# A change to a kernel

A Trainium2 kernel in raw Bass. Each change is traced through the code before it is run; then its result is given, and at the end why.

## The inputs

From the reference program:

~~~python
D_MODEL = 1024
BATCH = 1
SEQ = 256
DEPTH = 1
RET_HEADS = 8
RET_HEAD_DIM = 128
RET_WIDTH = RET_HEADS * RET_HEAD_DIM
RET_CHUNK = 128
ROPE_BASE = 10000.0
GN_EPS = 1e-5
POOL_WINDOWS = (2, 4, 8, 16)
POOL_GROUPS = len(POOL_WINDOWS)
POOL_WIDTH = D_MODEL
POOL_GROUP = POOL_WIDTH // POOL_GROUPS
N_BRANCHES = 2
IN_WIDTH = 4 * RET_WIDTH + POOL_WIDTH + N_BRANCHES * D_MODEL
N_EXPERTS = 32
TOP_K = 4
D_FF = D_MODEL
SWIGLU_ALPHA = 1.702
SWIGLU_LIMIT = 7.0
EXPERT_BLOCK = 128
PLE_DIM = 256
RMS_EPS = 1e-6
kernel_name = "hybrid_retention_pool_moe_block"
_drawn_inputs = setup_inputs
def setup_inputs(seed: int = 0) -> dict:
    key = jax.random.key(seed)
    ks = jax.random.split(key, 24)
    f32 = jnp.float32
    nrm = lambda k, shape, scale: jax.random.normal(k, shape, f32) * scale
    L = DEPTH
    return {
        "x": nrm(ks[0], (BATCH, SEQ, D_MODEL), 1.0),
        "p": nrm(ks[1], (DEPTH, BATCH, SEQ, PLE_DIM), 1.0),
        "positions": jnp.broadcast_to(jnp.arange(SEQ, dtype=jnp.int32)[None], (BATCH, SEQ)),
        "g_mix_norm": 1.0 + nrm(ks[2], (L, D_MODEL), 0.05),
        "w_in": nrm(ks[3], (L, D_MODEL, IN_WIDTH), D_MODEL ** -0.5),
        "g_ret_norm": 1.0 + nrm(ks[4], (L, RET_WIDTH), 0.05),
        "w_pool": nrm(ks[5], (L, POOL_GROUPS, POOL_GROUP, POOL_GROUP), POOL_GROUP ** -0.5),
        "pool_scale": 1.0 + nrm(ks[6], (L, POOL_WIDTH), 0.05),
        "w_branch": nrm(ks[7], (L, N_BRANCHES, RET_WIDTH, D_MODEL), RET_WIDTH ** -0.5),
        "w_out": nrm(ks[8], (L, D_MODEL, D_MODEL), D_MODEL ** -0.5),
        "g_ffn_norm": 1.0 + nrm(ks[9], (L, D_MODEL), 0.05),
        "w_router": nrm(ks[10], (L, D_MODEL, N_EXPERTS), D_MODEL ** -0.5),
        "b_router": nrm(ks[11], (L, N_EXPERTS), 0.01),
        "w_gate_up": nrm(ks[12], (L, N_EXPERTS, D_MODEL, 2 * D_FF), D_MODEL ** -0.5),
        "b_gate_up": nrm(ks[13], (L, N_EXPERTS, 2 * D_FF), 0.01),
        "w_down": nrm(ks[14], (L, N_EXPERTS, D_FF, D_MODEL), D_FF ** -0.5),
        "b_down": nrm(ks[15], (L, N_EXPERTS, D_MODEL), 0.01),
        "g_ple_norm": 1.0 + nrm(ks[16], (L, D_MODEL), 0.05),
        "w_ple_gate": nrm(ks[17], (L, D_MODEL, D_MODEL), D_MODEL ** -0.5),
        "w_ple_proj": nrm(ks[18], (L, PLE_DIM, D_MODEL), PLE_DIM ** -0.5),
        "g_final": 1.0 + nrm(ks[19], (D_MODEL,), 0.05),
    }
def setup_inputs(seed=0):
    import zlib
    import numpy as np
    out = dict(_drawn_inputs(seed))
    spreads = {}
    factors = {'b_gate_up': 8.0, 'b_down': 8.0, 'g_ple_norm': 7.371}
    for name, (base, spread) in spreads.items():
        noise = np.random.default_rng([zlib.crc32(name.encode()), seed]).standard_normal(out[name].shape)
        drawn = base * np.exp(spread * noise) if base else spread * noise
        out[name] = __import__('jax').numpy.asarray(drawn.astype(out[name].dtype))
    for name, factor in factors.items():
        out[name] = (out[name] * factor).astype(out[name].dtype)
    return out
~~~

## The kernel

This version passes the check below. Parts that the changes do not touch are left out, as marked.

~~~python
from contextlib import ExitStack
import concourse.bass as bass
from concourse import mybir
F32 = mybir.dt.float32
F32R = mybir.dt.float32r
I32 = mybir.dt.int32
ALU = mybir.AluOpType
ACT = mybir.ActivationFunctionType
AX = mybir.AxisListType
P = 128
SEQ, D = 256, 1024
TILES = SEQ // P
KD = D // P
HEADS = 8
N_EXPERTS, TOP_K = 32, 4
# ... lines 16 to 24 left out
SLOTS, SLOT = 12, 2048
N = 512
COLUMN_BLOCKS = [0, 1, 2, 3, 4, 5, 8, 9, 6, 7, 10, 11, 12, 13]
POOL_AFTER = 12
MIXER_SLOTS = 6
POOL_CHUNK = 2 * POOL_AFTER
BRANCH, OUT = len(COLUMN_BLOCKS), len(COLUMN_BLOCKS) + 4
MIXER_BLOCKS = OUT + 2
MIXER_CHUNKS = 2 * MIXER_BLOCKS + 1
PARTS = 4
# ... lines 35 to 50 stand in the diff
def ahead(block):
    return min(PARTS * (block + 1) + PIECES, PARTS * MIXER_BLOCKS)
IDENT, INVF = 0, P
EARLY = INVF + 64
TRI = EARLY
ONES = TRI + P
# ... lines 57 to 61 left out
POOLM = EYE + N_EXPERTS
# ... lines 63 to 67 left out
        self.gathered = sem(tag + "_gathered")
        self.hg_ready = sem(tag + "_hg_ready")
        self.sel_ready = sem(tag + "_sel_ready")
        self.gate_ready = sem(tag + "_gate_ready")
        self.up_read = sem(tag + "_up_read")
# ... lines 73 to 75 left out
        self.actT_ready = sem(tag + "_actT_ready")
        self.os_ready = sem(tag + "_os_ready")
        self.sw_ready = sem(tag + "_sw_ready")
        self.swt_done = sem(tag + "_swt_done")
        self.st_ready = sem(tag + "_st_ready")
        self.scattered = sem(tag + "_scattered")
        self.acc_done = sem(tag + "_acc_done")
        self.chunk_used = sem(tag + "_chunk_used")
        self.pair_done = sem(tag + "_pair_done")
        self.order = sem(tag + "_order")
        self.loaded = [sem(f"{tag}_loaded{i}") for i in range(BIGS)]
class Count:
    def __init__(self):
        self.n, self.base = 0, 0
    def enter(self, turns_before, per_turn):
        self.start, self.per_turn, self.before = self.n, per_turn, self.n
        self.base, self.n = turns_before * per_turn, self.n
# ... lines 93 to 97 left out
def build(nc, t):
    ctx = ExitStack()
    with ctx:
        def sem(name):
            return ctx.enter_context(nc.semaphore(name))
        def sb(name, shape, over=None, before=0):
            views = []
            if over:
                with ExitStack() as freed:
                    if before:
                        freed.enter_context(nc.sbuf_tensor(name + "_before", [P, before], F32))
# ... lines 109 to 115 stand in the diff
        hT, over_hT = sb("hT", transposed, (("over_hT", transposed),))
        B = [sb(f"B{i}", [P, 2048], ((f"over_B{i}", transposed),)) for i in range(9)]
        over_B2, over_B3, over_B4, over_B5 = (B[i][1] for i in (2, 3, 4, 5))
        B = [buffers[0] for buffers in B]
# ... lines 120 to 129 left out
        ps = ctx.enter_context(nc.psum_tensor("ps", [P, 8, N], F32))
        ident = const[:, IDENT:IDENT + P]
        tri = const[:, TRI:TRI + P]
        ones = const[:, ONES:ONES + P]
# ... lines 134 to 160 left out
        gate, up, sig = B[0][:, D:2 * D], B[1][:, 0:D], B[1][:, D:2 * D]
# ... lines 162 to 164 left out
        actT = B[2][:, 0:D].rearrange("p (k s) -> p k s", k=KD)
        slot_rows = B[2][:, D:2 * D]
        scatterT = B[3][:, 0:SEQ]
        onehot, weighted = (B[3][:, i:i + SEQ].rearrange("p (t s) -> p t s", t=TILES) for i in (256, 512))
        p_in = B[3][:, 768:1280].rearrange("p (t n) -> p t n", t=TILES)
        pT = B[3][:, 1280:1792].rearrange("p (c s) -> p c s", c=2)
        EP = N_EXPERTS + 2
        at = [0]
# ... lines 173 to 175 left out
        combT = piece(SEQ)[0:N_EXPERTS, :]
        rank = piece(TILES * EP).rearrange("p (t e) -> p t e", t=TILES)
        comb = piece(TILES * EP).rearrange("p (t e) -> p t e", t=TILES)
# ... lines 179 to 181 left out
        mask = piece(TILES * N_EXPERTS).rearrange("p (t e) -> p t e", t=TILES)
# ... lines 183 to 185 left out
        count_f = piece(N_EXPERTS)[0:1, :]
# ... lines 187 to 193 left out
        ple = rows(B[7])
        b_down = B[8][0:N_EXPERTS, 0:D]
# ... lines 196 to 206 left out
        vec_order = sem("vec_order")
        extra_loaded = [sem(f"extra_loaded{i}") for i in range(EXTRAS)]
        mixer_loaded = [sem(f"mixer_loaded{i}") for i in range(MIXER_SLOTS)]
        hi_ready, lo_ready = sem("hi_ready"), sem("lo_ready")
# ... lines 211 to 216 left out
        hT_first, logitT_psum, logitT_ready = map(sem, ("hT_first", "logitT_psum", "logitT_ready"))
# ... lines 218 to 228 left out
        mask_ready, comb_ready, route_psum, route_ready = map(sem, ("mask_ready", "comb_ready", "route_psum", "route_ready"))
        bias_psum, bias_read, ple_read = map(sem, ("bias_psum", "bias_read", "ple_read"))
        pT_psum, pT_ready, ple_psum = sem("pT_psum"), sem("pT_ready"), sem("ple_psum")
        gate_sig, out_ready = sem("gate_sig"), sem("out_ready")
        first = ExpertSemaphores(sem, "first")
        more = ExpertSemaphores(sem, "more")
        used, loaded = first.chunk_used, first.loaded
        fine_loaded = mixer_loaded + [sem(f"fine_loaded{i}") for i in range(MIXER_SLOTS, SLOTS)]
        block = ctx.enter_context(nc.Block())
        def two_banks(b):
# ... lines 239 to 245 stand in the diff
            dve_blocks = [0, 1, 2, 3, 8, 9]
            if j in dve_blocks:
# ... lines 248 to 310 stand in the diff
            with eng.If(top_count > BLOCK):
                if before:
                    eng.wait_ge(*before)
                with eng.Fori(0, N_EXPERTS) as e:
                    for half in range(2):
                        low = (1 + 2 * half) * BLOCK
                        n_tokens = eng.value_load(counts[0:1, bass.ds(e, 1)], min_val=0, max_val=SEQ)
                        with eng.If(n_tokens > low):
                            body(2 * e + half, e, low)
                            eng.sem_inc(left_body[name], 1)
# ... lines 321 to 326 left out
        def _(sp):
# ... lines 328 to 357 left out
            for half in range(2):
                for n in range(2):
                    load(chunk, w_out[:, 4 * half:4 * half + 4, n * N:(n + 1) * N], 4)
                    chunk += 1
# ... lines 362 to 389 stand in the diff
            sp.wait_ge(piece_used, PARTS * (BRANCH + 3))
            load_fine(12)
# ... lines 392 to 431 stand in the diff
                    sp.sem_inc(more.loaded[s], 32)
            sp.wait_ge(route_ready, 1)
            more_pairs("sp", sp, body, skipped, before=(used, ALL_USED))
            w_gate = t["w_ple_gate"][0].rearrange("(k p) n -> p k n", p=P)
# ... lines 436 to 444 stand in the diff
                sp.dma_start(t["y"][0, i * P:(i + 1) * P, :], result[:, i, :]).then_inc(stored, 16)
            sp.wait_ge(stored, 16 * TILES)
        @block.tensor
        def _(pe):
            def mm(out, lhsT, rhs, start, stop):
                return pe.matmul(out, lhsT, rhs, start=start, stop=stop, skip_group_check=True)
            def transpose_bank(src, bank, j, done):
# ... lines 452 to 456 left out
                last.then_inc(done, 1)
            def transpose16(src, done, free=None):
                for j in range(KD // 2):
                    if free:
                        semaphore, value, per_bank = free
                        pe.wait_ge(semaphore, value + per_bank * j)
# ... lines 463 to 475 stand in the diff
                    if ready:
                        pe.wait_ge(*ready(part))
                    pe.wait_ge(lo_ready, PARTS * block + part + 1)
                    products(PARTS * block + part, part, 0, parts, n_bank)
                    products(PARTS * block + part, part, 1, parts, n_bank).then_inc(piece_used, 1)
            def project_by_tile(block, parts, n_bank, first_done):
                for part in range(PARTS):
                    pe.wait_ge(lo_ready, PARTS * block + part + 1)
                    last = products(PARTS * block + part, part, 0, parts, n_bank)
                last.then_inc(first_done, 1)
                for part in range(PARTS):
                    products(PARTS * block + part, part, 1, parts, n_bank).then_inc(piece_used, 1)
            def up_bias(s, pair, banks=range(4)):
                pe.wait_ge(s.sel_ready, pair + 1)
                for n in banks:
                    mm(ps[:, n, :], sel[0:2 * N_EXPERTS, :], bias_all[:, n * N:(n + 1) * N], True, False)
# ... lines 492 to 641 left out
            def gather(s, pair):
# ... lines 643 to 650 left out
                last.then_inc(s.gathered, 1)
            def both(s, pair, weights, lhsT, c, width, bank, frees):
                for n in range(width // N):
                    for h in range(2):
                        last = mm(ps[h * BLOCK:(h + 1) * BLOCK, bank + n, :], lhsT[:, c, h * BLOCK:(h + 1) * BLOCK],
                                  weights(s, pair, h, c)[:, n * N:(n + 1) * N], width == D and c == 0, c == KD - 1)
# ... lines 657 to 771 stand in the diff
                pe.wait_ge(first.acc_done, 4 * PAIRS)
# ... lines 773 to 785 stand in the diff
            pe.wait_ge(x_ready, 2 * TILES + 4)
# ... lines 787 to 791 left out
        def _(pool):
            own = [0]
            def step(ins):
                own[0] += 1
                ins.then_inc(mean_square, 1)
                pool.wait_ge(mean_square, own[0])
# ... lines 798 to 813 left out
        def _(act_eng):
            e = act_eng
            e.dma_start(const[:, 0:EARLY], t["const"][:, 0:EARLY]).then_inc(early_loaded, 16)
            split = [0]
            def split_hi(end):
                for p in range(split[0], end):
                    if p % 2 == 0:
# ... lines 821 to 827 stand in the diff
                    if c % 2 == 0:
                        e.wait_ge(psum, n + c // 2 + 1)
                    nc.scalar.activation(parts[0][:, c, :], ps[:, bank + c // 2, (c % 2) * SEQ:(c % 2 + 1) * SEQ], ACT.Copy,
                                         scale=vecs[:, g + c:g + c + 1]).then_inc(done, 1)
# ... lines 832 to 925 left out
            def sigmoid(s, pair):
                e.wait_ge(s.gate_ready, pair + 1)
                nc.scalar.activation(sig, gate, ACT.Sigmoid, scale=ALPHA).then_inc(s.sig_ready, 1)
# ... lines 929 to 956 stand in the diff
                read_actT(more, j)
                read_down(more, j)
                e.wait_ge(more.pair_done, j + 1)
# ... lines 960 to 963 left out
            e.wait_ge(used, ALL_USED)
# ... lines 965 to 999 left out
        def _(dve):
# ... lines 1001 to 1003 left out
            def step(ins, s=None):
                s = s or order[0]
                c = counts_of.setdefault(id(s), Count())
                ins.then_inc(s, 1)
                c.n += 1
                dve.wait_ge(s, c.value())
            def own(s):
                return counts_of.setdefault(id(s), Count())
# ... lines 1012 to 1018 left out
            def post(ins, s):
                counts_of.setdefault(id(s), Count()).n += 1
                ins.then_inc(s, 1)
            split = [0]
# ... lines 1023 to 1030 stand in the diff
                    if c % 2 == 0:
                        dve.wait_ge(high, n + c + 2)
                    post(ve.scalar_tensor_tensor(parts[1][:, c, :], ps[:, bank + c // 2, (c % 2) * SEQ:(c % 2 + 1) * SEQ],
# ... lines 1034 to 1100 left out
            def select_bias(s, experts):
                for h, e in enumerate(experts):
                    (step if h else post)(ve.tensor_scalar(sel[0:2 * N_EXPERTS, h * BLOCK:(h + 1) * BLOCK], ones[0:2 * N_EXPERTS, 0:BLOCK],
                                                           const[0:2 * N_EXPERTS, bass.ds(e + EYE, 1)], None, ALU.mult),
                                          s.sel_ready if h else order[0])
# ... lines 1106 to 1182 left out
            def softmax():
                dve.wait_ge(exp_ready, TILES)
                step(ve.tensor_tensor(expo, expo, mask, ALU.mult))
                step(ve.tensor_reduce(tot, expo, AX.X, ALU.add))
                step(ve.reciprocal(tot, tot))
# ... lines 1188 to 1195 stand in the diff
            def make_onehot(s, experts, lows=(0, 0)):
                for h, (e, low) in enumerate(zip(experts, lows)):
                    for i in range(TILES):
                        last = h == 1 and i == TILES - 1
                        (step if last else post)(ve.tensor_scalar(onehot[:, i, h * BLOCK:(h + 1) * BLOCK],
                                                                  const[:, IOTA + low:IOTA + low + BLOCK],
                                                                  rank[:, i, bass.ds(e, 1)], None, ALU.is_equal),
                                                 s.onehot_ready if last else order[0])
            def make_weighted(s, experts, lows=(0, 0)):
                for h, (e, low) in enumerate(zip(experts, lows)):
                    for i in range(TILES):
                        last = h == 1 and i == TILES - 1
                        step(ve.tensor_scalar(weighted[:, i, h * BLOCK:(h + 1) * BLOCK],
                                              const[:, IOTA + low:IOTA + low + BLOCK],
                                              rank[:, i, bass.ds(e, 1)], comb[:, i, bass.ds(e, 1)],
                                              ALU.is_equal, ALU.mult), s.sw_ready if last else None)
            def read_gather(s, pair):
                dve.wait_ge(s.gathered, pair + 1)
                for b in range(2):
# ... lines 1215 to 1221 stand in the diff
                step(ve.scalar_tensor_tensor(up, up, 1.0, gate, ALU.add, ALU.mult))
                dve.wait_ge(s.sig_ready, pair + 1)
                for half in range(2):
                    columns = slice(half * N, (half + 1) * N)
# ... lines 1226 to 1285 stand in the diff
                for s, n in more_turn.items():
                    own(s).n, own(s).base = 0, j * n
# ... lines 1288 to 1295 left out
                dve.sem_inc(more.pair_done, 1)
# ... lines 1297 to 1349 left out
        at = POOLM + 3 * P * i
# ... lines 1351 to 1367 left out
~~~

## The check

Each version is built for the chip and then run in the instruction-level simulator with its race detector on. The run must end, and the outputs must be finite and agree with the reference within bounds. A version can fail by a data race, a semaphore race, a deadlock, NaN or inf, wrong values, a read of memory that it has not written, or a refusal by the build. The simulator fills memory that was never written with NaN and refuses most reads of bytes that still belong to an earlier tile.

## Change 1, to the kernel above

~~~diff
--- before.py
+++ after.py
@@ -35,16 +35,17 @@
 PIECE = 2 * N
 PIECES = 6
 PAIRS = N_EXPERTS // 2
-EMBED_PAIR, REST_PAIR = PAIRS // 4, PAIRS // 2
 BIG = 2 * SLOT
-FINE_UP, FINE = 2 * KD, 3 * KD
-BIG_UP, PER_PAIR = KD, KD + KD // 2
+FINE = 2 * KD
+BIG_UP, PER_TURN = KD, KD + KD // 2
 RING = (0, 1, 2, 4, 5, 3)
 BIGS = len(RING)
 FINE_RING = (0, 1, 2, 3, 4, 5, 8, 9, 10, 11, 6, 7)
-EXTRAS = 6
-ALL_USED = FINE + (PAIRS - 1) * PER_PAIR
+EXTRAS = FINE - SLOTS
+ALL_USED = FINE + (PAIRS - 1) * PER_TURN + KD // 2
+EMBED_TURN, ROUTE_TURN, BIAS_TURN = 5, 8, 11
 PLE_BLOCK = MIXER_BLOCKS
+PLE_RAW = (10, 11, 6, 7)
 def chunk_of(piece):
     c = piece // 2
     return c + (c >= POOL_CHUNK)
@@ -109,7 +110,8 @@
                     for n, part in over:
                         views.append(freed.enter_context(nc.sbuf_tensor(n, part, F32R)))
             return [ctx.enter_context(nc.sbuf_tensor(name, shape, F32))] + views
-        ring, w_split = sb("ring", [P, SLOTS, SLOT], (("w_split", [P, PIECES, 2, PIECE]),), MIXER_SLOTS * SLOT)
+        pieces = [P, PIECES, 2, PIECE]
+        ring, w_tail, w_split = sb("ring", [P, SLOTS, SLOT], (("w_tail", pieces), ("w_split", pieces)))
         x, = sb("x", [P, TILES, D])
         transposed = [P, KD, SEQ]
         xn, over_xn = sb("xn", [P, TILES, D], (("over_xn", transposed),))
@@ -239,7 +241,7 @@
             return ps[:, b:b + 2, :].rearrange("p b n -> p (b n)")
         def bank_cols(b, n=KD):
             return ps[:, b, :].rearrange("p (k s) -> p k s", k=n)
-        SUM_BANKS = (6, 7, 4, 5)
+        SUM_BANKS = (4, 5, 6, 7)
         def across(ap, n):
             return ap.unsqueeze(2).to_broadcast([P, ap.shape[1], n])
         def block_read(j):
@@ -248,63 +250,61 @@
                 return read_dve, 2 * (dve_blocks.index(j) + 1)
             act_blocks = [4, 5, 6, 7, 10, 11, 12, 13]
             return read_act, 2 * (act_blocks.index(j) + 1)
-        extra_places = (B[2][:, :], B[1][:, :], hT[:, :, :].rearrange("p k s -> p (k s)"), B[5][:, :], B[7][:, :], B[6][:, :])
+        extra_places = (B[2][:, :], B[7][:, :], B[6][:, :], B[1][:, :])
         def is_fine(s, pair):
             return s is first and isinstance(pair, int) and pair == 0
-        def fine_unit(f):
-            if f < SLOTS:
-                return FINE_RING[f]
-            return FINE_RING[f - SLOTS] if f >= SLOTS + EXTRAS else None
+        def is_last_down(s, pair):
+            return s is first and isinstance(pair, int) and pair == PAIRS - 1
         def fine_slot(f):
-            return extra_places[f - SLOTS] if fine_unit(f) is None else ring[:, fine_unit(f), :]
+            return extra_places[f - SLOTS] if f >= SLOTS else ring[:, FINE_RING[f], :]
         def fine_signal(f):
-            return extra_loaded[f - SLOTS] if fine_unit(f) is None else fine_loaded[fine_unit(f)]
+            return extra_loaded[f - SLOTS] if f >= SLOTS else fine_loaded[FINE_RING[f]]
         def big_slot(q):
             at = RING[q % BIGS]
             return ring[:, 2 * at:2 * at + 2, :].rearrange("p a n -> p (a n)")
+        def down_chunk(s, pair, h, c):
+            return (0 if is_last_down(s, pair) else BIG_UP) + 2 * (c // 4) + h
         def up_weights(s, pair, h, c):
             if is_fine(s, pair):
                 return fine_slot(2 * c + h)
             return big_slot(2 * (c // 2) + h)[:, (c % 2) * SLOT:(c % 2 + 1) * SLOT]
         def down_weights(s, pair, h, c):
-            if is_fine(s, pair):
-                return fine_slot(FINE_UP + 2 * (c // 2) + h)[:, (c % 2) * D:(c % 2 + 1) * D]
-            return big_slot(BIG_UP + 2 * (c // 4) + h)[:, (c % 4) * D:(c % 4 + 1) * D]
-        def blocks_of(s, pair, down):
-            if is_fine(s, pair):
-                return 2 if down else 1
-            return 4 if down else 2
-        def used_after(s, pair, down):
-            if is_fine(s, pair):
-                return FINE if down else FINE_UP
-            done = PER_PAIR if down else BIG_UP
-            return PER_PAIR * pair + done + (FINE - PER_PAIR if s is first else 0)
+            return big_slot(down_chunk(s, pair, h, c))[:, (c % 4) * D:(c % 4 + 1) * D]
+        def used_up(s, pair):
+            if s is more:
+                return PER_TURN * pair + BIG_UP
+            return FINE if is_fine(s, pair) else PER_TURN * pair + FINE - PER_TURN + BIG_UP
+        def used_down(s, pair):
+            if s is more:
+                return PER_TURN * pair + PER_TURN
+            return ALL_USED if is_last_down(s, pair) else PER_TURN * pair + PER_TURN + FINE
         def piece_of(p):
-            at = p // 2 - 2 * PLE_BLOCK if p >= PARTS * PLE_BLOCK else chunk_of(p) % MIXER_SLOTS
+            at = PLE_RAW[p // 2 - 2 * PLE_BLOCK] if p >= PARTS * PLE_BLOCK else chunk_of(p) % MIXER_SLOTS
             return ring[:, at, (p % 2) * PIECE:(p % 2 + 1) * PIECE]
+        def split_of(p):
+            if p >= PARTS * PLE_BLOCK:
+                return w_tail[:, (p - PARTS * PLE_BLOCK) % PIECES, :, :]
+            return w_split[:, p % PIECES, :, :]
         def piece_loaded(eng, p):
             if p >= PARTS * PLE_BLOCK:
-                at = p // 2 - 2 * PLE_BLOCK
-                eng.wait_ge(mixer_loaded[at], 16 * (turns_before(at) + 2))
+                eng.wait_ge(fine_loaded[PLE_RAW[p // 2 - 2 * PLE_BLOCK]], 32)
             else:
                 c = chunk_of(p)
                 eng.wait_ge(mixer_loaded[c % MIXER_SLOTS], 16 * (c // MIXER_SLOTS + 1))
         def turns_before(unit):
             return len(range(unit, MIXER_CHUNKS, MIXER_SLOTS)) if unit < MIXER_SLOTS else 0
         def fine_ready(eng, f):
-            if fine_unit(f) is None:
-                eng.wait_ge(fine_signal(f), 16)
+            before = turns_before(FINE_RING[f]) if f < SLOTS else 0
+            eng.wait_ge(fine_signal(f), 16 * (before + 1))
+        def up_ready(eng, s, pair, h, c):
+            if is_fine(s, pair):
+                fine_ready(eng, 2 * c + h)
             else:
-                again = f >= SLOTS + EXTRAS
-                eng.wait_ge(fine_signal(f), 16 * (turns_before(fine_unit(f)) + 1 + again))
-        def big_ready(eng, s, pair, q):
-            before = 1 if s is first else 0
-            eng.wait_ge(s.loaded[RING[q % BIGS]], 32 * pair + 16 * (q // BIGS + 1) - 32 * before)
-        def expert_ready(eng, s, pair, h, c, down):
-            if is_fine(s, pair):
-                fine_ready(eng, FINE_UP + 2 * (c // 2) + h if down else 2 * c + h)
-            else:
-                big_ready(eng, s, pair, BIG_UP + 2 * (c // 4) + h if down else 2 * (c // 2) + h)
+                q = 2 * (c // 2) + h
+                eng.wait_ge(s.loaded[RING[q % BIGS]], 32 * pair + 16 * (q // BIGS + 1) - (32 if s is first else 0))
+        def down_ready(eng, s, pair, h, c):
+            q = down_chunk(s, pair, h, c)
+            eng.wait_ge(s.loaded[RING[q % BIGS]], 32 * pair + 16 * (q // BIGS + 1))
         left_body = {n: sem(f"left_body_{n}") for n in ("sp", "pe", "act", "dve")}
         def more_pairs(name, eng, body, skipped, before=None):
             top_count = eng.value_load(count_top[0:1, 0:1], min_val=0, max_val=SEQ)
@@ -362,28 +362,25 @@
             assert chunk == MIXER_CHUNKS
             def load_fine(f):
                 e, c = f % 2, f // 2
-                if f < FINE_UP:
-                    w = t["w_gate_up"][0, e, 2 * P * (c // 2):2 * P * (c // 2 + 1), :]
-                    w = w.rearrange("(p j) n -> p j n", j=2)[:, c % 2, :]
+                w = t["w_gate_up"][0, e, 2 * P * (c // 2):2 * P * (c // 2 + 1), :]
+                sp.dma_start(fine_slot(f), w.rearrange("(p j) n -> p j n", j=2)[:, c % 2, :]).then_inc(fine_signal(f), 16)
+            def load_up(s, q, e):
+                w = t["w_gate_up"][0, bass.ds(e, 1), 2 * P * (q // 2):2 * P * (q // 2 + 1), :]
+                sp.dma_start(big_slot(q), w.rearrange("e (p j) n -> p (e j n)", j=2)).then_inc(s.loaded[RING[q % BIGS]], 16)
+            def load_down(s, q, m, e):
+                w = t["w_down"][0, bass.ds(e, 1), 4 * P * m:4 * P * (m + 1), :]
+                sp.dma_start(big_slot(q), w.rearrange("e (p j) n -> p (e j n)", j=4)).then_inc(s.loaded[RING[q % BIGS]], 16)
+            def load_turn(q, turn):
+                if q < BIG_UP:
+                    load_up(first, q, 2 * turn + q % 2)
                 else:
-                    c -= KD
-                    w = t["w_down"][0, e, 4 * P * (c // 2):4 * P * (c // 2 + 1), :]
-                    w = w.rearrange("(p j) n -> p j n", j=4)[:, 2 * (c % 2):2 * (c % 2) + 2, :].rearrange("p j n -> p (j n)")
-                sp.dma_start(fine_slot(f), w).then_inc(fine_signal(f), 16)
-            def load_big(s, q, e):
-                if q < BIG_UP:
-                    m = q // 2
-                    w = t["w_gate_up"][0, bass.ds(e, 1), 2 * P * m:2 * P * (m + 1), :].rearrange("e (p j) n -> p (e j n)", j=2)
-                else:
-                    m = (q - BIG_UP) // 2
-                    w = t["w_down"][0, bass.ds(e, 1), 4 * P * m:4 * P * (m + 1), :].rearrange("e (p j) n -> p (e j n)", j=4)
-                sp.dma_start(big_slot(q), w).then_inc(s.loaded[RING[q % BIGS]], 16)
+                    load_down(first, q, (q - BIG_UP) // 2, 2 * turn - 2 + q % 2)
             def load_early(f):
                 former = MIXER_CHUNKS - 1 - (MIXER_CHUNKS - 1 - f) % MIXER_SLOTS
                 sp.wait_ge(lo_ready, 2 * (former - 1) + 2)
                 load_fine(f)
             def load_after_piece(f):
-                piece = PARTS * MIXER_BLOCKS - 1 - (PARTS * MIXER_BLOCKS - 1 - (fine_unit(f) - MIXER_SLOTS)) % PIECES
+                piece = PARTS * MIXER_BLOCKS - 1 - (PARTS * MIXER_BLOCKS - 1 - (FINE_RING[f] - MIXER_SLOTS)) % PIECES
                 sp.wait_ge(piece_used, piece + 1)
                 load_fine(f)
             load_early(5)
@@ -392,40 +389,37 @@
             load_early(0)
             load_early(1)
             sp.wait_ge(branch_read, 3)
-            load_fine(16)
+            load_fine(13)
             load_early(2)
             load_early(3)
             sp.wait_ge(branch_read, 4)
-            load_fine(17)
+            load_fine(14)
             sp.wait_ge(mT_psum, 4)
-            load_fine(13)
+            load_fine(15)
             load_early(4)
-            for f in range(6, 12):
+            for f in range(6, SLOTS):
                 load_after_piece(f)
-            load_fine(15)
-            sp.wait_ge(logitT_psum, 1)
-            load_fine(14)
-            for q in range(3):
+            for q in range(BIGS):
                 sp.wait_ge(used, 2 * q + 2)
-                load_big(first, q, 2 + q % 2)
-            for f in range(SLOTS + EXTRAS, FINE):
-                sp.wait_ge(used, f - SLOTS - EXTRAS + 7)
-                load_fine(f)
-            for q in range(3, BIGS):
-                sp.wait_ge(used, SLOTS + EXTRAS + 2 * (q - 3) + 2)
-                load_big(first, q, 2 + q % 2)
-            for q in range(BIGS, PER_PAIR):
+                load_turn(q, 1)
+            for q in range(BIGS, PER_TURN):
                 sp.wait_ge(used, FINE + q - BIGS + 1)
-                load_big(first, q, 2 + q % 2)
-            with sp.Fori(2, PAIRS) as pair:
-                for q in range(PER_PAIR):
-                    sp.wait_ge(used, PER_PAIR * pair + q + FINE - PER_PAIR - BIGS + 1)
-                    load_big(first, q, 2 * pair + q % 2)
+                load_turn(q, 1)
+            with sp.Fori(2, PAIRS) as turn:
+                for q in range(PER_TURN):
+                    sp.wait_ge(used, PER_TURN * turn + q + FINE - PER_TURN - BIGS + 1)
+                    load_turn(q, turn)
+            for q in range(KD // 2):
+                sp.wait_ge(used, PER_TURN * (PAIRS - 1) + q + FINE - BIGS + 1)
+                load_down(first, q, q // 2, N_EXPERTS - 2 + q % 2)
             def body(j, e, low):
-                for q in range(PER_PAIR):
+                for q in range(PER_TURN):
                     if q >= BIGS:
-                        sp.wait_ge(more.chunk_used, PER_PAIR * j + q - BIGS + 1)
-                    load_big(more, q, e)
+                        sp.wait_ge(more.chunk_used, PER_TURN * j + q - BIGS + 1)
+                    if q < BIG_UP:
+                        load_up(more, q, e)
+                    else:
+                        load_down(more, q, (q - BIG_UP) // 2, e)
                 sp.wait_ge(more.pair_done, j + 1)
             def skipped():
                 for s in range(BIGS):
@@ -436,9 +430,9 @@
             for n in range(2):
                 for half in range(2):
                     at = 2 * n + half
-                    sp.wait_ge(used, ALL_USED - BIGS + at // 2 + 1)
-                    sp.dma_start(ring[:, at, :].rearrange("p (k n) -> p k n", k=4),
-                                 w_gate[:, 4 * half:4 * half + 4, n * N:(n + 1) * N]).then_inc(mixer_loaded[at], 16)
+                    sp.wait_ge(used, ALL_USED - BIGS + n + 1)
+                    sp.dma_start(ring[:, PLE_RAW[at], :].rearrange("p (k n) -> p k n", k=4),
+                                 w_gate[:, 4 * half:4 * half + 4, n * N:(n + 1) * N]).then_inc(fine_loaded[PLE_RAW[at]], 16)
             for i in range(TILES):
                 sp.wait_ge(scaled, i + 1)
                 sp.wait_ge(out_ready, i + 1)
@@ -463,13 +457,13 @@
                     transpose_bank(src, 4 + j, j, done)
             def products(piece, part, i, parts, n_bank):
                 hi, lo = parts
-                at = piece % PIECES
+                split = split_of(piece)
                 out, tokens = ps[:, n_bank + i, :], slice(i * P, (i + 1) * P)
                 for kk in range(2):
                     c, columns = 2 * part + kk, slice(kk * N, (kk + 1) * N)
-                    mm(out, hi[:, c, tokens], w_split[:, at, 0, columns], c == 0, False)
-                    mm(out, hi[:, c, tokens], w_split[:, at, 1, columns], False, False)
-                    last = mm(out, lo[:, c, tokens], w_split[:, at, 0, columns], False, c == KD - 1)
+                    mm(out, hi[:, c, tokens], split[:, 0, columns], c == 0, False)
+                    mm(out, hi[:, c, tokens], split[:, 1, columns], False, False)
+                    last = mm(out, lo[:, c, tokens], split[:, 0, columns], False, c == KD - 1)
                 return last
             def project(block, parts, n_bank, ready=None):
                 for part in range(PARTS):
@@ -657,115 +651,122 @@
                         if frees and n == width // N - 1:
                             last.then_inc(s.chunk_used, 1)
             def gate_up(s, pair):
-                per = blocks_of(s, pair, False)
+                per = 1 if is_fine(s, pair) else 2
                 for c in range(KD):
                     if c % 4 == 0:
                         pe.wait_ge(s.hg_ready, 2 * pair + 1 + c // 4)
                     if c % per == 0:
                         for h in range(2):
-                            expert_ready(pe, s, pair, h, c, False)
+                            up_ready(pe, s, pair, h, c)
                     both(s, pair, up_weights, hg, c, 2 * D, 0, c % per == per - 1)
             def act_to_width(s, pair):
                 for half in range(2):
                     pe.wait_ge(s.act_ready, 2 * pair + half + 1)
                     for j in range(4):
-                        last = pe.transpose(ps[:, half, j * P:(j + 1) * P], gate[:, half * N + j:(half + 1) * N:4], ident)
+                        last = pe.transpose(ps[:, 6 + half, j * P:(j + 1) * P], gate[:, half * N + j:(half + 1) * N:4], ident)
                     last.then_inc(s.act_xposed, 1)
             def down(s, pair, bank=4):
-                per = blocks_of(s, pair, True)
                 for c in range(KD):
                     if c % 4 == 0:
                         pe.wait_ge(s.actT_ready, 2 * pair + 1 + c // 4)
-                    if c % per == 0:
                         for h in range(2):
-                            expert_ready(pe, s, pair, h, c, True)
-                    both(s, pair, down_weights, actT, c, D, bank, c % per == per - 1)
+                            down_ready(pe, s, pair, h, c)
+                    both(s, pair, down_weights, actT, c, D, bank, c % 4 == 3)
             def scatter_weights(s, pair):
                 pe.wait_ge(s.sw_ready, pair + 1)
-                pe.wait_ge(s.up_read, pair + 1)
                 for i in range(TILES):
-                    last = pe.transpose(ps[:, 2, i * P:(i + 1) * P], weighted[:, i, :], ident)
+                    last = pe.transpose(ps[:, 3, i * P:(i + 1) * P], weighted[:, i, :], ident)
                 last.then_inc(s.swt_done, 1)
-            def scatter(s, pair):
+            def scatter(s, pair, actT_read=None):
                 pe.wait_ge(s.st_ready, pair + 1)
                 pe.wait_ge(s.os_ready, pair + 1)
                 for i in range(4):
                     n, tile = i // 2, i % 2
+                    if actT_read is not None and n:
+                        pe.wait_ge(s.actT_ready, actT_read + i - 1)
                     mm(ps[:, SUM_BANKS[i], :], scatterT[:, tile * P:(tile + 1) * P],
                        slot_rows[:, n * N:(n + 1) * N], True, True).then_inc(s.scattered, 1)
-            def project_ple():
-                pe.wait_ge(first.os_ready, EMBED_PAIR + 1)
-                pe.wait_ge(first.hg_ready, 2 * (EMBED_PAIR + 2))
+            def project_ple(turn):
+                pe.wait_ge(first.up_read, turn + 1)
                 pe.wait_ge(p_loaded, 16)
                 pe.wait_ge(proj_loaded, 16)
                 for c in range(2):
                     for i in range(TILES):
-                        last = pe.transpose(ps[:, 4, c * SEQ + i * P:c * SEQ + (i + 1) * P],
+                        last = pe.transpose(ps[:, 3, c * SEQ + i * P:c * SEQ + (i + 1) * P],
                                             p_in[:, i, c * P:(c + 1) * P], ident)
                 last.then_inc(pT_psum, 1)
                 pe.wait_ge(pT_ready, 1)
                 for i in range(4):
                     n, tile = i // 2, i % 2
                     for c in range(2):
-                        last = mm(ps[:, SUM_BANKS[i], :], pT[:, c, tile * P:(tile + 1) * P],
+                        last = mm(ps[:, i, :], pT[:, c, tile * P:(tile + 1) * P],
                                   w_proj[:, c, n * N:(n + 1) * N], c == 0, c == 1)
                     last.then_inc(ple_psum, 1)
-            def route_rest():
+                pe.wait_ge(ple_read, 4)
+            def route_rest(turn):
                 pe.wait_ge(comb_ready, 1)
-                pe.wait_ge(first.hg_ready, 2 * (REST_PAIR + 2))
+                pe.wait_ge(first.up_read, turn + 1)
                 for i in range(TILES):
-                    pe.transpose(ps[0:N_EXPERTS, 7, i * P:(i + 1) * P], comb[:, i, 0:N_EXPERTS], ident)
+                    pe.transpose(ps[0:N_EXPERTS, 3, i * P:(i + 1) * P], comb[:, i, 0:N_EXPERTS], ident)
                 for i in range(TILES):
-                    last = mm(ps[0:1, 7, SEQ:SEQ + N_EXPERTS], ones[:, 0:1], mask[:, i, :], i == 0, i == TILES - 1)
+                    last = mm(ps[0:1, 3, SEQ:SEQ + N_EXPERTS], ones[:, 0:1], mask[:, i, :], i == 0, i == TILES - 1)
                 last.then_inc(route_psum, 1)
-            def output_bias():
+                pe.wait_ge(route_ready, 1)
+            def output_bias(turn):
                 pe.wait_ge(late_loaded, 32)
-                pe.wait_ge(first.os_ready, REST_PAIR + 1)
                 pe.wait_ge(route_ready, 1)
+                pe.wait_ge(first.up_read, turn + 1)
                 for i in range(4):
                     n, tile = i // 2, i % 2
-                    mm(ps[:, SUM_BANKS[i], :], combT[:, tile * P:(tile + 1) * P], b_down[:, n * N:(n + 1) * N],
+                    mm(ps[:, i, :], combT[:, tile * P:(tile + 1) * P], b_down[:, n * N:(n + 1) * N],
                        True, True).then_inc(bias_psum, 1)
-            def pair_steps(pair, is_first=False, is_last=False, has_rest=False, has_embedding=False):
+                pe.wait_ge(bias_read, 4)
+            def pair_turn(turn, is_first=False, is_last=False):
                 if not is_first:
-                    pe.wait_ge(first.st_ready, pair)
-                    up_bias(first, pair)
-                gate_up(first, pair)
+                    pe.wait_ge(first.up_read, turn)
+                    scatter_weights(first, turn - 2)
+                act_to_width(first, turn - 1)
+                pe.wait_ge(first.up_read, turn)
+                up_bias(first, turn, range(0, 3))
                 if not is_first:
-                    scatter(first, pair - 1)
-                    scatter_weights(first, pair)
-                    act_to_width(first, pair)
-                    if not is_last:
-                        pe.wait_ge(first.acc_done, 4 * pair - 2)
-                        gather(first, pair + 1)
+                    pe.wait_ge(first.st_ready, turn - 1)
+                up_bias(first, turn, range(3, 4))
+                if not is_first:
+                    scatter(first, turn - 2, 2 * turn - 1)
+                gate_up(first, turn)
+                if is_first:
+                    pe.wait_ge(first.actT_ready, 2 * turn)
                 else:
-                    gather(first, 1)
-                    scatter_weights(first, 0)
-                    act_to_width(first, 0)
-                if is_last:
-                    pe.wait_ge(first.acc_done, 4 * pair - 2)
-                elif not is_first:
-                    pe.wait_ge(first.acc_done, 4 * pair)
-                down(first, pair, 6 if is_last else 4)
-                if has_embedding:
-                    project_ple()
-                    pe.wait_ge(ple_read, 4)
-                if has_rest:
-                    route_rest()
-                    output_bias()
-                    pe.wait_ge(bias_read, 4)
+                    pe.wait_ge(first.acc_done, 4 * turn - 4)
+                if not is_last:
+                    gather(first, turn + 1)
+                down(first, turn - 1)
             pe.wait_ge(xn_ready, TILES)
             gather(first, 0)
-            pair_steps(0, is_first=True)
-            with pe.Fori(1, EMBED_PAIR) as pair:
-                pair_steps(pair)
-            pair_steps(EMBED_PAIR, has_embedding=True)
-            with pe.Fori(EMBED_PAIR + 1, REST_PAIR) as pair:
-                pair_steps(pair)
-            pair_steps(REST_PAIR, has_rest=True)
-            with pe.Fori(REST_PAIR + 1, PAIRS - 1) as pair:
-                pair_steps(pair)
-            pair_steps(PAIRS - 1, is_last=True)
+            gate_up(first, 0)
+            gather(first, 1)
+            pair_turn(1, is_first=True)
+            with pe.Fori(2, EMBED_TURN) as turn:
+                pair_turn(turn)
+            pair_turn(EMBED_TURN)
+            project_ple(EMBED_TURN)
+            with pe.Fori(EMBED_TURN + 1, ROUTE_TURN) as turn:
+                pair_turn(turn)
+            pair_turn(ROUTE_TURN)
+            route_rest(ROUTE_TURN)
+            with pe.Fori(ROUTE_TURN + 1, BIAS_TURN) as turn:
+                pair_turn(turn)
+            pair_turn(BIAS_TURN)
+            output_bias(BIAS_TURN)
+            with pe.Fori(BIAS_TURN + 1, PAIRS - 1) as turn:
+                pair_turn(turn)
+            pair_turn(PAIRS - 1, is_last=True)
+            pe.wait_ge(first.up_read, PAIRS)
+            scatter_weights(first, PAIRS - 2)
+            act_to_width(first, PAIRS - 1)
+            scatter(first, PAIRS - 2, 2 * PAIRS - 1)
+            scatter_weights(first, PAIRS - 1)
+            down(first, PAIRS - 1, 0)
             pe.wait_ge(first.acc_done, 4 * (PAIRS - 1))
             scatter(first, PAIRS - 1)
             def body(j, e, low):
@@ -773,13 +774,14 @@
                 gather(more, j)
                 up_bias(more, j)
                 gate_up(more, j)
+                pe.wait_ge(more.up_read, j + 1)
                 scatter_weights(more, j)
                 act_to_width(more, j)
                 down(more, j)
                 scatter(more, j)
                 pe.wait_ge(more.pair_done, j + 1)
             def skipped():
-                for s, n in ((more.gathered, 1), (more.chunk_used, PER_PAIR), (more.swt_done, 1),
+                for s, n in ((more.gathered, 1), (more.chunk_used, PER_TURN), (more.swt_done, 1),
                              (more.act_xposed, 2), (more.scattered, 4)):
                     pe.sem_inc(s, n)
             more_pairs("pe", pe, body, skipped)
@@ -821,7 +823,7 @@
                         piece_loaded(e, p)
                     if p >= PIECES:
                         e.wait_ge(piece_used, p - PIECES + 1)
-                    nc.scalar.copy(w_split[:, p % PIECES, 0, :], piece_of(p)).then_inc(hi_ready, 1)
+                    nc.scalar.copy(split_of(p)[:, 0, :], piece_of(p)).then_inc(hi_ready, 1)
                 split[0] = max(end, split[0])
             def high(parts, psum, n, g, done, bank=4, blocks=range(KD)):
                 for c in blocks:
@@ -929,28 +931,26 @@
             def read_actT(s, pair):
                 for half in range(2):
                     e.wait_ge(s.act_xposed, 2 * pair + half + 1)
-                    nc.scalar.copy(B[2][:, half * N:(half + 1) * N], ps[:, half, :]).then_inc(s.actT_ready, 1)
+                    nc.scalar.copy(B[2][:, half * N:(half + 1) * N], ps[:, 6 + half, :]).then_inc(s.actT_ready, 1)
             def read_down(s, pair, bank=4):
-                e.wait_ge(s.chunk_used, used_after(s, pair, True))
+                e.wait_ge(s.chunk_used, used_down(s, pair))
                 nc.scalar.copy(slot_rows, two_banks(bank)).then_inc(s.os_ready, 1)
+            def pair_turn(turn):
+                read_actT(first, turn - 1)
+                sigmoid(first, turn)
+                read_down(first, turn - 1)
             sigmoid(first, 0)
-            read_actT(first, 0)
-            read_down(first, 0)
-            def inner_pair(pair):
-                sigmoid(first, pair)
-                read_actT(first, pair)
-                read_down(first, pair)
             e.dma_start(w_proj, t["w_ple_proj"][0].rearrange("(c p) n -> p c n", p=P)).then_inc(proj_loaded, 16)
-            with e.Fori(1, EMBED_PAIR) as pair:
-                inner_pair(pair)
-            inner_pair(EMBED_PAIR)
+            pair_turn(1)
+            with e.Fori(2, EMBED_TURN) as turn:
+                pair_turn(turn)
+            pair_turn(EMBED_TURN)
             e.wait_ge(pT_psum, 1)
-            nc.scalar.copy(pT, bank_cols(4, 2)).then_inc(pT_ready, 1)
-            with e.Fori(EMBED_PAIR + 1, PAIRS - 1) as pair:
-                inner_pair(pair)
-            sigmoid(first, PAIRS - 1)
+            nc.scalar.copy(pT, bank_cols(3, 2)).then_inc(pT_ready, 1)
+            with e.Fori(EMBED_TURN + 1, PAIRS) as turn:
+                pair_turn(turn)
             read_actT(first, PAIRS - 1)
-            read_down(first, PAIRS - 1, 6)
+            read_down(first, PAIRS - 1, 0)
             def body(j, ex, low):
                 e.wait_ge(first.scattered, 4 * PAIRS)
                 sigmoid(more, j)
@@ -1023,8 +1023,8 @@
             def split_lo(end):
                 for p in range(split[0], end):
                     dve.wait_ge(hi_ready, p + 1)
-                    post(ve.tensor_tensor(w_split[:, p % PIECES, 1, :], piece_of(p), w_split[:, p % PIECES, 0, :].bitcast(F32),
-                                          ALU.subtract), lo_ready)
+                    hi, lo = split_of(p)[:, 0, :], split_of(p)[:, 1, :]
+                    post(ve.tensor_tensor(lo, piece_of(p), hi.bitcast(F32), ALU.subtract), lo_ready)
                 split[0] = max(end, split[0])
             def low(parts, g, high, n, done, bank=4, blocks=range(KD)):
                 for c in blocks:
@@ -1188,8 +1188,8 @@
                 step(ve.tensor_tensor(comb[:, :, 0:N_EXPERTS], expo, across(tot, N_EXPERTS), ALU.mult), comb_ready)
             def read_route():
                 dve.wait_ge(route_psum, 2)
-                step(ve.tensor_copy(combT, ps[0:N_EXPERTS, 7, 0:SEQ]))
-                step(ve.tensor_copy(count_f, ps[0:1, 7, SEQ:SEQ + N_EXPERTS]))
+                step(ve.tensor_copy(combT, ps[0:N_EXPERTS, 3, 0:SEQ]))
+                step(ve.tensor_copy(count_f, ps[0:1, 3, SEQ:SEQ + N_EXPERTS]))
                 step(ve.tensor_copy(counts, count_f))
                 step(ve.tensor_reduce(count_top_f, count_f, AX.X, ALU.max))
                 step(ve.tensor_copy(count_top, count_top_f), route_ready)
@@ -1215,7 +1215,7 @@
                     g = vecs[:, G_HG + 4 * b:G_HG + 4 * b + 4]
                     step(ve.tensor_tensor(hg[:, 4 * b:4 * b + 4, :], bank_cols(6 + b, 4), across(g, P), ALU.mult), s.hg_ready)
             def clamp(s, pair):
-                dve.wait_ge(s.chunk_used, used_after(s, pair, False))
+                dve.wait_ge(s.chunk_used, used_up(s, pair))
                 step(ve.tensor_scalar(gate, two_banks(0), LIMIT, None, ALU.min), s.gate_ready)
                 step(ve.tensor_scalar(up, two_banks(2), LIMIT, -LIMIT, ALU.min, ALU.max), s.up_read)
             def activate(s, pair):
@@ -1226,60 +1226,73 @@
                     step(ve.tensor_tensor(gate[:, columns], up[:, columns], sig[:, columns], ALU.mult), s.act_ready)
             def read_weights(s, pair):
                 dve.wait_ge(s.swt_done, pair + 1)
-                step(ve.tensor_copy(scatterT, ps[:, 2, 0:SEQ]), s.st_ready)
+                step(ve.tensor_copy(scatterT, ps[:, 3, 0:SEQ]), s.st_ready)
             def accumulate(s, pair):
                 for i in range(4):
                     dve.wait_ge(s.scattered, 4 * pair + i + 1)
                     n, tile = i // 2, i % 2
                     z = x[:, tile, n * N:(n + 1) * N]
                     step(ve.tensor_tensor(z, z, ps[:, SUM_BANKS[i], :], ALU.add), s.acc_done)
-            def pair_steps(pair, is_first=False, is_last=False, has_rest=False, has_embedding=False):
+            def pair_turn(turn, is_first=False, is_last=False):
+                if not is_first:
+                    read_weights(first, turn - 2)
+                    accumulate(first, turn - 2)
                 if not is_last:
-                    make_onehot(first, (2 * pair + 2, 2 * pair + 3))
-                make_weighted(first, (2 * pair, 2 * pair + 1))
-                clamp(first, pair)
+                    make_onehot(first, (2 * turn + 2, 2 * turn + 3))
+                make_weighted(first, (2 * turn - 2, 2 * turn - 1))
+                clamp(first, turn)
                 if not is_last:
-                    select_bias(first, (2 * pair + 2, 2 * pair + 3))
-                activate(first, pair)
-                if not is_first:
-                    accumulate(first, pair - 1)
-                read_weights(first, pair)
+                    select_bias(first, (2 * turn + 2, 2 * turn + 3))
+                activate(first, turn)
                 if not is_last:
-                    read_gather(first, pair + 1)
-                if has_embedding:
-                    for i in range(4):
-                        dve.wait_ge(ple_psum, i + 1)
-                        n, tile = i // 2, i % 2
-                        step(ve.tensor_copy(ple[:, tile, n * N:(n + 1) * N], ps[:, SUM_BANKS[i], :]), ple_read)
-                if has_rest:
-                    read_route()
-                    for i in range(4):
-                        dve.wait_ge(bias_psum, i + 1)
-                        n, tile = i // 2, i % 2
-                        z = x[:, tile, n * N:(n + 1) * N]
-                        step(ve.tensor_tensor(z, z, ps[:, SUM_BANKS[i], :], ALU.add), bias_read)
+                    read_gather(first, turn + 1)
+            def read_ple():
+                for i in range(4):
+                    dve.wait_ge(ple_psum, i + 1)
+                    n, tile = i // 2, i % 2
+                    step(ve.tensor_copy(ple[:, tile, n * N:(n + 1) * N], ps[:, i, :]), ple_read)
+            def add_output_bias():
+                for i in range(4):
+                    dve.wait_ge(bias_psum, i + 1)
+                    n, tile = i // 2, i % 2
+                    z = x[:, tile, n * N:(n + 1) * N]
+                    step(ve.tensor_tensor(z, z, ps[:, i, :], ALU.add), bias_read)
             make_onehot(first, (0, 1))
             softmax()
             read_gather(first, 0)
-            pair_steps(0, is_first=True)
+            make_onehot(first, (2, 3))
+            clamp(first, 0)
+            select_bias(first, (2, 3))
+            activate(first, 0)
+            read_gather(first, 1)
+            pair_turn(1, is_first=True)
             def per_turn(s, order_sem):
                 return {s.onehot_ready: 1, s.sw_ready: 1, s.gate_ready: 1, s.up_read: 1, s.acc_done: 4,
                         s.act_ready: 2, s.hg_ready: 2, s.st_ready: 1, s.sel_ready: 1,
                         order_sem: 3 + 3 + 1 + 1}
-            turn = per_turn(first, vec_order)
-            def inner_pairs(begin, end):
-                with dve.Fori(begin, end) as pair:
-                    for s, n in turn.items():
-                        own(s).enter(pair - begin, n)
-                    pair_steps(pair)
-                    for s in turn:
+            steady = per_turn(first, vec_order)
+            def inner_turns(begin, end):
+                with dve.Fori(begin, end) as turn:
+                    for s, n in steady.items():
+                        own(s).enter(turn - begin, n)
+                    pair_turn(turn)
+                    for s in steady:
                         own(s).leave(end - begin)
-            inner_pairs(1, EMBED_PAIR)
-            pair_steps(EMBED_PAIR, has_embedding=True)
-            inner_pairs(EMBED_PAIR + 1, REST_PAIR)
-            pair_steps(REST_PAIR, has_rest=True)
-            inner_pairs(REST_PAIR + 1, PAIRS - 1)
-            pair_steps(PAIRS - 1, is_last=True)
+            inner_turns(2, EMBED_TURN)
+            pair_turn(EMBED_TURN)
+            read_ple()
+            inner_turns(EMBED_TURN + 1, ROUTE_TURN)
+            pair_turn(ROUTE_TURN)
+            read_route()
+            inner_turns(ROUTE_TURN + 1, BIAS_TURN)
+            pair_turn(BIAS_TURN)
+            add_output_bias()
+            inner_turns(BIAS_TURN + 1, PAIRS - 1)
+            pair_turn(PAIRS - 1, is_last=True)
+            read_weights(first, PAIRS - 2)
+            make_weighted(first, (N_EXPERTS - 2, N_EXPERTS - 1))
+            accumulate(first, PAIRS - 2)
+            read_weights(first, PAIRS - 1)
             accumulate(first, PAIRS - 1)
             more_turn = per_turn(more, more.order)
             def body(j, e, low):
~~~

### Trace

1. Diff hunks in order.
   - Constants: FINE=16, PER_TURN=12, EXTRAS=4, ALL_USED=16+15·12+4=200, PLE_RAW=(10,11,6,7).
   - `sb("ring"...)`: w_tail joins w_split under ring.
   - SUM_BANKS becomes (4,5,6,7).
   - Slot helpers: extra_places, big_slot, down_chunk, used_up, used_down, split_of, up_ready, down_ready.
   - sp: load_up, load_down, load_turn, load waits; gate weights of the last projection go to units 10, 11, 6, 7.
   - PE: act_to_width moves to banks 6 and 7, scatter_weights to bank 3, scatter gains actT_ready waits, pair_steps becomes pair_turn with down one pair late.
   - ACT: read_actT reads banks 6 and 7; pair_turn order is read_actT, sigmoid, read_down.
   - DVE: read_route and read_weights use bank 3; pair_turn order changes; the three one-off jobs are split out.

2. Space. Is ring still large enough for its overlays? One `pieces` tensor is 6·2·1024·4 = 49152 bytes per partition, and two make 98304. Ring is 12·2048·4 = 98304. The former 6·2048·4 = 49152 bytes of padding are replaced by w_tail, so w_split keeps its address and nothing grows.

3. Fine loads. f=12 to 15 go to B2, B7, B6, B1. The former places behind the same waits were B2, then B7 (f=16, `branch_read` 3), B6 (f=17, `branch_read` 4) and B1 (f=13, `mT_psum` 4). Buffers and waits are paired as before. B1 also holds `up` and `sig`, but clamp(0) waits `used_up`=16, after the last chunk. f=0 to 11 keep their slots. Closed.

4. Big loads. q=0 waits used 2 and overwrites units 0,1, which are fine chunks 0,1; q=3 waits 8 and overwrites units 8,9, chunks 6,7; q=5 waits 12 and overwrites units 6,7, chunks 10,11. q=6 of turn 1 waits 17, the first up chunk of pair 1. Middle trip: turn 2, q=0 waits 12·2+0+16−12−6+1=23, the seventh chunk of turn 1, q=6, which is the last user of RING[0]. Consumption counts: down(0) q=8 waits `loaded[2]` ≥ 32, supplied by q=2 and q=8. Pair 1 up q=0 waits 32+16−32=16. The numbers fit. At the end, used_down(15)=200=16+180+4.

5. Banks 6 and 7 now carry gather results, act transposes and half of the scatter sums. read_gather still reads `bank_cols(6 + b, 4)`. The body of gather is partly left out, but its consumer fixes its banks, and its last line is `last.then_inc(s.gathered, 1)`, so no wait follows that.

6. First trip on PE: gather(0), gate_up(0), gather(1), then pair_turn(1). With is_first the first block is skipped, so the very next call is act_to_width(0). It waits `s.act_ready, 1` and transposes into `ps[:, 6 + half, ...]`, bank 6; then act_ready 2, bank 7.

7. DVE in the same span: clamp(0), select_bias, `activate(first, 0)`, then `read_gather(first, 1)`. activate posts act_ready 1 after its first half and 2 after its second. Only afterwards does read_gather(1) read bank 6 and then bank 7, posting hg_ready 3 and 4.

8. Question: does any wait hold the PE transposes behind read_gather(1)? hg_ready for pair 1 is awaited in gate_up(1) (`2 * pair + 1 + c // 4` = 3), which stands after act_to_width(0). act_ready 1 is posted before read_gather even starts, and sel_ready and up_read are posted earlier still. In the removed code act_to_width used banks 0 and 1, so this pairing did not arise. Nothing orders PE's bank 6 write with DVE's bank 6 read. As DVE still has the second half of activate to do, the transposes probably land on the gathered tokens first. The Trainium skill's PSUM page says that engines touching one bank and quadrant must be kept apart by semaphores, which is exactly what is missing here.

9. Middle trip, turn t: gather(t+1) writes banks 6,7 at the end of PE's turn; DVE reads it after activate(t); PE's turn t+1 runs act_to_width(t) after act_ready 2t+1. `up_read` and swt do not cover the read either, and the same pair is unordered wherever no one-off job (project_ple, route_rest, output_bias) stands between the two turns. In the last turn no gather follows.

10. The scatter waits. `pe.wait_ge(s.actT_ready, actT_read + i - 1)` with actT_read=2t−1: at turn 2, actT_read is 3, so i=2 waits 4 and i=3 waits 5. read_actT posts two per pair, so pairs 0 and 1 give 4. Can the fifth arrive? It comes from read_actT(2), which waits act_xposed 5 from act_to_width(2) in PE's turn 3, behind this wait. It cannot. The epilogue would want 33 of 32 as well. So PE stops for ever at turn 2.

11. Are the counts of step 10 right? down(t−1) waits 2t−1 and 2t, and the is_first branch waits 2 at turn 1; both agree with two per pair. No printed line posts to first.actT_ready otherwise.

12. Other bank moves. scatter_weights(t−2) takes bank 3 after up_read t, so the up product has been read; up_bias on bank 3 waits st_ready t−1, so scatterT was copied out. scatter into banks 4,5 waits os_ready t−1, after read_down(t−2). down(t−1) follows `acc_done` 4t−4, the sums of pair t−2 read. project_ple, route_rest and output_bias each end on a wait for their reader, or on route_ready. These close.

13. Late part. w_tail lies on units 0 to 5, while raw pieces lie in 6, 7, 10, 11, so the bytes of split and raw are disjoint. The final order of ACT and DVE there is partly left out, and execution does not reach it.

14. Ranking. Two faults follow from printed lines. The bank 6 conflict of steps 6 to 8 lies in turn 1, ahead of the stop in turn 2, and is unordered on every schedule; the race detector should meet it first. The endless wait on actT_ready is the next failure and would show if the detector were silent. Forecast: a data race on PSUM bank 6 between the transposes of act_to_width(0) and read_gather(1).

Verdict before the run: it fails with a data race (chance of passing: 2 in 100).

### Result

The version failed with a data race.

~~~text
PsumBankConflict: PSUM bank conflict (core 0): DVE READ(ps) and the earlier PE WRITE(ps) both use PSUM bank 6, partitions 0-31, and nothing orders them: the earlier instruction is PE instruction #1264 and engine DVE is only synchronized with PE instructions through #1260.
Prior Instruction I-1969 :  PE Matmult out=[dt.float32@ps_set+3456:[[4096, 128], [1, 128]]] in=[dt.float32@const_set:[[3376, 128], [1, 128]], dt.float32@B0_set+1027:[[2048, 128], [4, 128]]] start_tensor_calc=True stop_tensor_calc=True is_transpose=True tile_size=(128, 128) tile_position=(0, 0)  update:S[first_act_xposed]++1
Current Instruction I-5308 : DVE TensorTensor wait:S[first_gathered]>=2 out=[dt.float32@B0_set:[[2048, 128], [1, 512]]] in=[dt.float32@ps_set+3072:[[4096, 128], [1, 512]], dt.float32@vecs_set+40:[[48, 128], [1, 4], [0, 128]]] op=AluOpType.mult  update:S[first_hg_ready]++1
~~~

## Trying a fix

Step 8 found this. PE #1264, the j=3 transpose at `ps_set+3456`, writes bank 6; DVE's `first_gathered>=2` read at `ps_set+3072` is ordered only through PE #1260. `act_to_width(first, turn - 1)` needs `hg_ready` 2·turn+2 first. Step 10's `actT_ready` 5 of 4 needs i − 2.

~~~diff
--- before.py
+++ after.py
@@ -684,5 +684,5 @@
                     n, tile = i // 2, i % 2
                     if actT_read is not None and n:
-                        pe.wait_ge(s.actT_ready, actT_read + i - 1)
+                        pe.wait_ge(s.actT_ready, actT_read + i - 2)
                     mm(ps[:, SUM_BANKS[i], :], scatterT[:, tile * P:(tile + 1) * P],
                        slot_rows[:, n * N:(n + 1) * N], True, True).then_inc(s.scattered, 1)
@@ -726,4 +726,5 @@
                     pe.wait_ge(first.up_read, turn)
                     scatter_weights(first, turn - 2)
+                pe.wait_ge(first.hg_ready, 2 * turn + 2)
                 act_to_width(first, turn - 1)
                 pe.wait_ge(first.up_read, turn)
~~~

`read_gather(first, turn)` ends DVE's previous turn and posts `hg_ready` 2·turn+2, before anything that needs PE's present turn, so the new wait closes the bank conflict without a cycle. Scatter now waits 2·turn−1 for bank 6 and 2·turn for bank 7, and 31 and 32 in the epilogue; all arrive. `act_to_width(first, PAIRS - 1)` follows no gather. The remaining risk lies in the `more` body and the last projection, partly left out. Chance of passing: 84 in 100.

The patched version passed the check.

The pass bears out the bank 6 race and shows that the `hg_ready` wait brings no deadlock; the patched version was not run on a chip. The patch cures the fault. It orders slightly more than it must: bank 6's transposes also wait for bank 7's read. The hang at `actT_ready` never showed in a run, and no run tested `actT_read + i - 2` alone, so its need rests on the count.

## Why change 1 failed

Engines touching one PSUM bank and quadrant need a semaphore between them, as the message and the Trainium skill's PSUM page say. Before the change the transposes went to banks 0 and 1, and `scatter_weights` first waited for `up_read`, posted after `clamp` had read both. That page measured wrong reads and status 1004 on such overlaps, so a run on the chip could go wrong too (not run).

The trace in hindsight. Steps 6 to 8 decided it and hold.

Step 9 is false in "gather(t+1) writes banks 6,7 at the end of PE's turn": `down(first, turn - 1)` follows the gather in `pair_turn`. The missing order stands regardless. Step 5 rested on a partly left-out `gather`; the message's bank 6 read, which waits for `first_gathered`, removes that doubt for bank 6.

Step 10's second fault recounts correctly.

To carry over. When a change moves one engine's result into PSUM banks that another stage already uses, find for each bank and quadrant the accesses by other engines before and after each moved access, and check that each is ordered against it. For a read of the old contents, the new writer must wait, directly or through a chain of waits, on a post that comes only once that read has completed. A wait on an earlier post from the reader's engine does not cover it.
